# A change to a kernel

A Trainium2 kernel in Tile for eight cores. Each change is traced through the code before it is run; then its result is given, and at the end why.

## The inputs

From the reference program:

~~~python
D_MODEL = 1024
BATCH = 1
SEQ = 256
DEPTH = 1
D_MIX = D_MODEL
ATTN_WIDTH = D_MIX // 2
CONV_WIDTH = D_MIX - ATTN_WIDTH
N_HEADS = 8
HEAD_DIM = ATTN_WIDTH // N_HEADS
CONV_KERNEL = 31
MOBA_BLOCK = 256
MOBA_TOPK = 3
Q_CHUNK = 64
ROPE_THETA = 10000.0
D_FF = -(-8 * D_MODEL // (3 * 256)) * 256
EPS = 1e-6
D_IN = 3 * ATTN_WIDTH + 2 * CONV_WIDTH
kernel_name = "hymba_conformer_moba_swiglu"
_drawn_inputs = setup_float32
def setup_float32(seed: int = 0) -> dict:
    key = jax.random.key(0)
    ks = jax.random.split(key, 16)
    f32 = jnp.float32
    L = DEPTH
    def nrm(k, shape, scale):
        return jax.random.normal(k, shape, f32) * scale
    return {
        "x": jax.random.normal(ks[0], (BATCH, SEQ, D_MODEL), f32),
        "norm1_g": 1.0 + nrm(ks[1], (L, D_MODEL), 0.02),
        "w_in": nrm(ks[2], (L, D_MODEL, D_IN), D_MODEL ** -0.5),
        "glu_b": nrm(ks[3], (L, 2 * CONV_WIDTH), 0.02),
        "q_norm_g": 1.0 + nrm(ks[4], (L, HEAD_DIM), 0.02),
        "k_norm_g": 1.0 + nrm(ks[5], (L, HEAD_DIM), 0.02),
        "dw_w": nrm(ks[6], (L, CONV_KERNEL, CONV_WIDTH), CONV_KERNEL ** -0.5),
        "dw_b": nrm(ks[7], (L, CONV_WIDTH), 0.02),
        "conv_ln_g": 1.0 + nrm(ks[8], (L, CONV_WIDTH), 0.02),
        "conv_ln_b": nrm(ks[9], (L, CONV_WIDTH), 0.02),
        "w_out": nrm(ks[10], (L, D_MIX, D_MODEL), D_MIX ** -0.5),
        "norm2_g": 1.0 + nrm(ks[11], (L, D_MODEL), 0.02),
        "w_gate": nrm(ks[12], (L, D_MODEL, D_FF), D_MODEL ** -0.5),
        "w_up": nrm(ks[13], (L, D_MODEL, D_FF), D_MODEL ** -0.5),
        "w_down": nrm(ks[14], (L, D_FF, D_MODEL), D_FF ** -0.5),
    }
def setup_float32(seed=0):
    import zlib
    import numpy as np
    out = dict(_drawn_inputs(seed))
    spreads = {}
    factors = {'norm1_g': 4.977,
     'glu_b': 6.43,
     'q_norm_g': 8.0,
     'k_norm_g': 8.0,
     'dw_b': 9.299,
     'conv_ln_g': 19.186,
     'conv_ln_b': 19.161,
     'norm2_g': 4.096}
    for name, (base, spread) in spreads.items():
        noise = np.random.default_rng([zlib.crc32(name.encode()), seed]).standard_normal(out[name].shape)
        drawn = base * np.exp(spread * noise) if base else spread * noise
        out[name] = __import__('jax').numpy.asarray(drawn.astype(out[name].dtype))
    for name, factor in factors.items():
        out[name] = (out[name] * factor).astype(out[name].dtype)
    return out
def setup_inputs():
    return {k: jnp.asarray(v).astype(jnp.bfloat16) for k, v in setup_float32(0).items()}
~~~

## The kernel

This version passes the check below.

~~~python
import numpy as np
from concourse import mybir
import concourse.bass as bass
F32 = mybir.dt.float32
BF = mybir.dt.bfloat16
ALU = mybir.AluOpType
ACTF = mybir.ActivationFunctionType
AX = mybir.AxisListType
G = [list(range(8))]
ALLAX = ("core_a", "core_b", "hbm")
def input_shard_spec():
    return {
        "w_out": (None, None, ALLAX),
        "w_gate": (None, None, ALLAX),
        "w_up": (None, None, ALLAX),
        "w_down": (None, None, ALLAX),
        "dw_w": (None, None, ALLAX),
        "dw_b": (None, ALLAX),
        "conv_ln_g": (None, ALLAX),
        "conv_ln_b": (None, ALLAX),
        "norm2_g": (None, ALLAX),
    }
def _consts():
    pos = np.arange(256, dtype=np.float32)
    inv = (10000.0 ** (-np.arange(0, 64, 2, dtype=np.float32) / 64)).astype(np.float32)
    ang = pos[:, None] * inv[None, :]
    cos, sin = np.cos(ang), np.sin(ang)
    tab = np.stack([cos, -sin, sin], 1).reshape(2, 128, 3, 32).transpose(1, 0, 2, 3)
    return tab.reshape(128, 192)
def kernel(tc, ins, outs):
    nc = tc.nc
    cs_d = nc.inline_tensor(_consts(), name="c_cs")
    x = ins["x"][0]
    out = outs[0][0]
    w_in = ins["w_in"][0]
    sync = mybir.DependencyInfo(mybir.DependencyClass.Sync, mybir.DependencyReason.DATA)
    def after(later, earlier):
        tc.add_manual_dep(later.ins, earlier.ins.name, sync, reason="load placement")
    with tc.sbuf_pool(name="sb", bufs=1) as sb, tc.psum_pool(name="ps", bufs=1) as ps, \
            nc.allow_non_contiguous_dma(reason="column slices"):
        T = lambda shape, dt, name: sb.tile(shape, dt, name=name)
        def P(shape, dt, name, tag):
            return ps.tile(shape, dt, name=name, tag=tag, bufs=4 if tag == "mm" else 2)
        stg = T([128, 8, 4], F32, "stg")
        SP = ((0, 64), (64, 64), (128, 128))
        mix = [T([128, 8, n], BF, f"mix{q}") for q, (_, n) in enumerate(SP)]
        h2 = [T([128, 8, 128], BF, f"h2_{t}") for t in range(2)]
        s2g = [T([128, 8, 1], F32, f"s2g{t}") for t in range(2)]
        ag = [[T([128, w, 128], BF, f"ag{t}{f}") for f, w in enumerate((8, 8, 6))] for t in range(2)]
        y = [T([128, 8, 128], BF, f"y{t}") for t in range(2)]
        shared = [stg] + s2g + mix + h2 + ag[0] + ag[1] + y
        xh = [T([128, 2, 512], BF, f"xh{c}") for c in range(2)]
        g1n = T([8, 128], BF, "g1n")
        win = [T([128, 8, 64], BF, f"win{b}") for b in range(5)]
        cs = T([128, 192], F32, "cs")
        gqk = T([128, 2, 64], BF, "gqk")
        dwn = T([31, 64], BF, "dwn")
        glun = T([2, 64], BF, "glun")
        dwbn = T([1, 64], BF, "dwbn")
        lnn = T([2, 64], BF, "lnn")
        g2n = T([1, 128], BF, "g2n")
        x_own = T([128, 2, 128], BF, "x_own")
        wout = T([128, 8, 128], BF, "wout")
        wg = T([128, 8, 352], BF, "wg")
        wu = T([128, 8, 352], BF, "wu")
        wd = T([128, 22, 128], BF, "wd")
        xr = x.rearrange("(t p) f -> p t f", p=128)
        wv = w_in.rearrange("(k p) (b f) -> p k b f", p=128, f=512)
        with tc.manual_schedule(), \
                tc.collective(replica_groups=G, shared_outs=[t[:] for t in shared], sems=14) as cc:
            sem_st, *sem_q, sem_y0, sem_ya, sem_y1 = cc.sems
            sem_m, sem_h, sem_s, sem_f = sem_q[0:3], sem_q[3:5], sem_q[5:3:-1], sem_q[6:10]
            def loads(items):
                done, todo, group = {}, [], []
                for k, (eng, tile, o, i) in enumerate(items):
                    if not isinstance(eng, tuple):
                        if group:
                            done[(s, 16 * len(group))] = group
                        s, group = tc.alloc_semaphore(f"ld_{tile.name}"), []
                    group.append(tile[:])
                    todo.append((eng[0] if isinstance(eng, tuple) else eng, o, i, s))
                done[(s, 16 * len(group))] = group
                with tc.tile_critical(done=done):
                    for eng, o, i, s in todo:
                        eng.dma_start(out=o, in_=i).then_inc(s, 16)
            def gather(dst, src, sem, pattern="R p f -> S p R f", **sizes):
                inc = cc.remote_dma_broadcast_einops(dst, src, remote_sem=sem, repeat=pattern, strict_dest=False,
                                                      sizes=sizes or None)
                cc.wait_inc(sem, inc, acquire=[dst])
            dum = T([128, 512], BF, "dum")
            nc.vector.memset(dum[:], 0.0)
            junk = T([1, 4], F32, "junk")
            nc.scalar.preload_act_table(ACTF.Exp)
            nc.scalar.dma_start(out=g1n[:], in_=ins["norm1_g"][0].rearrange("(k f) -> k f", f=128))
            for c in range(2):
                nc.sync.dma_start(out=xh[c][:], in_=xr[:, :, c * 512:(c + 1) * 512])
            nc.sync.dma_start(out=dwn[:], in_=ins["dw_w"][0])
            apid = nc.scalar.partition_id()
            for b in (4, 3):
                nc.scalar.dma_start(out=win[b][:], in_=wv[:, :, b, bass.ds(apid * 64, 64)])
            spid = nc.sync.partition_id()
            glu2 = ins["glu_b"][0].rearrange("(u f) -> u f", u=2)[:, bass.ds(spid * 64, 64)]
            wl = [(nc.sync, win[b], win[b][:], wv[:, :, b, bass.ds(spid * 64, 64)]) for b in range(3)]
            nc.sync.dma_start(out=glun[:], in_=glu2)
            nc.sync.dma_start(out=win[0][:], in_=wv[:, :, 0, bass.ds(spid * 64, 64)])
            loads(wl[1:2] + [((nc.sync,), dwbn, dwbn[:], ins["dw_b"][:, :])] + wl[2:3])
            nc.sync.dma_start(out=g2n[:], in_=ins["norm2_g"][:, :])
            for i, n in enumerate(("conv_ln_g", "conv_ln_b")):
                nc.sync.dma_start(out=lnn[i:i + 1, :], in_=ins[n][:, :])
            onesf = T([128, 128], F32, "ones")
            nc.gpsimd.memset(onesf[:], 1.0)
            ident = T([128, 128], BF, "ident")
            nc.gpsimd.affine_select(out=ident[:], in_=onesf[:], pattern=[[-1, 128]], compare_op=ALU.is_equal,
                                    fill=0.0, base=0, channel_multiplier=1)
            nc.gpsimd.dma_start(out=cs[:], in_=cs_d[:, :])
            for i, n in enumerate(("q_norm_g", "k_norm_g")):
                nc.gpsimd.dma_start(out=gqk[:, i, :], in_=ins[n][0].partition_broadcast(128))
            mask = T([128, 256], BF, "mask")
            nc.vector.memset(mask[:], 0.0)
            nc.gpsimd.affine_select(out=mask[:, 128:256], in_=mask[:, 0:128], pattern=[[-1, 128]],
                                    compare_op=ALU.is_ge, fill=-1e30, base=0, channel_multiplier=1)
            hsh = T([128, 288], BF, "hsh")
            nc.vector.memset(hsh[:, 0:30], 0.0)
            nc.vector.memset(hsh[:, 285:288], 0.0)
            mhalf = T([128, 4], F32, "mhalf")
            nc.vector.memset(mhalf[:], -0.5)
            onecb = T([128, 1], BF, "onecb")
            nc.vector.memset(onecb[:], 1.0)
            onesr = T([1, 128], BF, "onesr")
            nc.vector.memset(onesr[:], 1.0)
            identf = T([128, 128], F32, "identf")
            nc.vector.tensor_copy(identf[:], ident[:])
            ident2 = T([128, 64], BF, "ident2")
            for h in range(2):
                hs = slice(64 * h, 64 * h + 64)
                nc.vector.tensor_copy(ident2[hs, :], ident[hs, hs])
            part512 = T([128, 64], F32, "part512")
            nc.vector.memset(part512[:], 1.0 / 512)
            eps8 = T([128, 8], F32, "eps8")
            nc.vector.memset(eps8[:], 1e-6 / 8)
            warm = [0]
            def dummies(n, wp=None, tag="sm"):
                if wp is None:
                    warm[0] += 1
                    wp = P([128, 512], F32, f"warm{warm[0]}", tag)[:]
                for _ in range(n):
                    nc.tensor.matmul(wp, lhsT=dum[:, 0:128], rhs=dum[:], start=True, stop=True)
            nc.sync.dma_start(out=x_own[:], in_=xr[:, :, bass.ds(spid * 128, 128)])
            wov = ins["w_out"][0].rearrange("(s r p) f -> s p r f", s=2, p=64)
            for s in range(2):
                nc.sync.dma_start(out=wout[64 * s:64 * s + 64], in_=wov[s])
            wgv = ins["w_gate"][0].rearrange("(k p) f -> p k f", p=128)
            wuv = ins["w_up"][0].rearrange("(k p) f -> p k f", p=128)
            nc.sync.dma_start(out=wg[:, 0:4], in_=wgv[:, 0:4])
            w0 = P([128, 512], F32, "w0", "mm")[:]
            dummies(5, w0)
            ssx = T([128, 2, 2], F32, "ssx")
            sqj = T([128, 2, 512], BF, "sqj")
            sqk = T([128, 2, 512], BF, "sqk")
            def squares(c):
                nc.scalar.activation(out=sqj[:, c], in_=xh[c][:, 0, :], func=ACTF.Square, scale=1.0 / 32,
                                     accum_out=ssx[:, 0, c:c + 1])
                nc.vector.scalar_tensor_tensor(out=sqk[:, c], in0=xh[c][:, 1, :], scalar=1.0 / 1024, in1=xh[c][:, 1, :],
                                               op0=ALU.mult, op1=ALU.mult, accum_out=ssx[:, 1, c:c + 1])
            g1p = P([128, 8], BF, "g1p", "sm")
            nc.tensor.transpose(g1p[:], g1n[:], ident[0:8, 0:8])
            sc1 = T([128, 8], F32, "sc1")
            xgT = T([128, 8, 256], BF, "xgT")
            xts = {}
            def xT(k):
                xts[k] = P([128, 2, 128], BF, f"xt{k}", {2: "sm", 3: "mm", 4: "mm", 5: "mm", 7: "sm"}.get(k, "xt"))[:]
                for t in range(2):
                    nc.tensor.transpose(xts[k][:, t, :], xh[k // 4][:, t, (k % 4) * 128:(k % 4) * 128 + 128], ident[:])
            def xev(k, eng):
                src = xts[k].rearrange("p t f -> p (t f)")
                if eng == "v":
                    nc.vector.tensor_scalar(out=xgT[:, k, :], in0=src, scalar1=sc1[:, k:k + 1], scalar2=None,
                                            op0=ALU.mult)
                else:
                    nc.scalar.activation(out=xgT[:, k, :], in_=src, func=ACTF.Copy, scale=sc1[:, k:k + 1])
            v1t = P([128, 16], F32, "v1t", "sm")
            v1p = v1t[:]
            squares(0)
            nc.vector.tensor_copy(sc1[:], g1p[:])
            xT(0)
            dummies(1, w0)
            xT(1)
            xT(2)
            xev(0, "v")
            squares(1)
            xT(3)
            xev(1, "v")
            msx = T([128, 2], F32, "msx")
            nc.vector.scalar_tensor_tensor(out=msx[:], in0=ssx[:, :, 0], scalar=1e-6, in1=ssx[:, :, 1], op0=ALU.add,
                                           op1=ALU.add)
            rsx = T([128, 2], F32, "rsx")
            nc.gpsimd.tensor_tensor(out=rsx[:], in0=msx[:], in1=mhalf[:, 0:2], op=ALU.pow)
            xT(4)
            xT(5)
            for h in range(2):
                hs = slice(64 * h, 64 * h + 64)
                nc.tensor.matmul(v1t[hs, :], lhsT=dwn[:], rhs=ident[0:31, h:h + 31:2], start=True, stop=True)
            sc2 = T([128, 16], F32, "sc2")
            xev(2, "s")
            xev(3, "s")
            nc.vector.tensor_copy(sc2[:], v1p)
            dg = T([128, 16, 64], BF, "dg")
            nc.gpsimd.tensor_tensor(out=dg[:], in0=ident2[:].unsqueeze(1).to_broadcast([128, 16, 64]),
                                    in1=sc2[:].unsqueeze(2).to_broadcast([128, 16, 64]), op=ALU.mult)
            xT(6)
            xT(7)
            xev(4, "v")
            xev(5, "s")
            xev(6, "v")
            xev(7, "s")
            rbp = P([128, 128], F32, "rbp", "sm")
            rbc = T([128, 128], F32, "rbc")
            ga = {u: P([128, 128], F32, f"ga{u}", "mm")[:] for u in (4, 3)}
            for u in (4, 3):
                for k in range(8):
                    for t in range(2):
                        nc.tensor.matmul(ga[u][64 * t:64 * t + 64, :], lhsT=win[u][:, k, :],
                                         rhs=xgT[:, k, t * 128:(t + 1) * 128], start=(k == 0), stop=(k == 7))
                if u == 4:
                    for t in range(2):
                        nc.tensor.matmul(rbp[64 * t:64 * t + 64, :], lhsT=rsx[:, t:t + 1].to_broadcast([128, 64]),
                                         rhs=identf[:], start=True, stop=True)
                    v1q = P([128, 2], F32, "v1q", "sm")
                    for h in range(2):
                        nc.tensor.matmul(v1q[64 * h:64 * h + 64, :], lhsT=glun[:], rhs=ident[0:2, 0:2], start=True,
                                         stop=True)
            nc.vector.tensor_copy(rbc[:], rbp[:])
            glc = T([128, 2], F32, "glc")
            nc.scalar.mul(glc[:], v1q[:], 0.5)
            hgg, hglua = glc[:, 1:2], glc[:, 0:1]
            gsv = T([128, 128], F32, "gsv")
            nc.vector.tensor_tensor(out=gsv[:], in0=ga[4], in1=rbc[:], op=ALU.mult)
            th = T([128, 128], F32, "th")
            nc.scalar.activation(out=th[:], in_=gsv[:], func=ACTF.Tanh, scale=0.5, bias=hgg)
            asv = T([128, 128], F32, "asv")
            nc.vector.tensor_tensor(out=asv[:], in0=ga[3], in1=rbc[:], op=ALU.mult)
            as2 = T([128, 128], F32, "as2")
            nc.vector.tensor_scalar(out=as2[:], in0=asv[:], scalar1=0.5, scalar2=hglua, op0=ALU.mult, op1=ALU.add)
            for t, o in ((0, 30), (1, 157)):
                hs = slice(64 * t, 64 * t + 64)
                nc.vector.scalar_tensor_tensor(out=hsh[hs, o:o + 128], in0=th[hs], scalar=1.0, in1=as2[hs],
                                               op0=ALU.add, op1=ALU.mult)
            nc.vector.tensor_copy(hsh[64:128, 29:157], hsh[0:64, 30:158])
            nc.vector.tensor_copy(hsh[0:64, 158:286], hsh[64:128, 157:285])
            At = T([128, 2, 4, 32], F32, "At")
            Bt = T([128, 2, 2, 2, 32], F32, "Bt")
            tabs = cs[:, 0:192].rearrange("p (t c d) -> p t c d", t=2, c=3)
            g4 = gqk.rearrange("p i (s d) -> p (i s) d", s=2)
            nc.gpsimd.tensor_tensor(out=At[:], in0=tabs[:, :, 0, :].unsqueeze(2).to_broadcast([128, 2, 4, 32]),
                                    in1=g4.unsqueeze(1).to_broadcast([128, 2, 4, 32]), op=ALU.mult)
            for s in range(2):
                nc.gpsimd.tensor_tensor(out=Bt[:, :, :, s, :],
                                        in0=tabs[:, :, 1 + s, :].unsqueeze(2).to_broadcast([128, 2, 2, 32]),
                                        in1=gqk[:, :, 32 - 32 * s:64 - 32 * s].unsqueeze(1).to_broadcast([128, 2, 2, 32]),
                                        op=ALU.mult)
            qk = P([128, 2, 2, 64], F32, "qk", "mm")[:]
            for i in range(2):
                for t in range(2):
                    for k in range(8):
                        nc.tensor.matmul(qk[:, t, i, :], lhsT=xgT[:, k, t * 128:(t + 1) * 128], rhs=win[i][:, k, :],
                                         start=(k == 0), stop=(k == 7))
            v2p = P([128, 4], F32, "v2p", "sm")
            nc.tensor.matmul(v2p[64:128, 0:2], lhsT=lnn[:], rhs=ident[0:2, 0:2], start=True, stop=True)
            nc.tensor.matmul(v2p[:, 3:4], lhsT=g2n[:], rhs=ident[0:1, 0:1], start=True, stop=True)
            cv = [P([128, 64], F32, f"cv{t}", "xt")[:] for t in range(2)]
            for t in range(2):
                nc.tensor.matmul(cv[t], lhsT=onesr[:], rhs=dwbn[:], start=True, stop=False)
                for j in range(16):
                    nc.tensor.matmul(cv[t], lhsT=hsh[:, 2 * j + 128 * t:2 * j + 128 * t + 128], rhs=dg[:, j, :],
                                     start=False, stop=(j == 15))
            sq2 = T([128, 4, 64], F32, "sq2")
            nc.scalar.activation(out=sq2[:], in_=qk.rearrange("p t i d -> p (t i) d"), func=ACTF.Square)
            ssq = T([128, 2, 2], F32, "ssq")
            nc.vector.tensor_reduce(out=ssq[:].rearrange("p i t -> p t i"),
                                    in_=sq2[:].rearrange("p (t i) d -> p t i d", t=2), axis=AX.X, op=ALU.add)
            m1 = T([128, 2, 2, 64], F32, "m1")
            nc.vector.tensor_tensor(out=m1[:].rearrange("p t i d -> p t (i d)"),
                                    in0=qk.rearrange("p t i d -> p t (i d)"),
                                    in1=At[:].rearrange("p t a d -> p t (a d)"), op=ALU.mult)
            y4 = T([128, 2, 2], F32, "y4")
            nc.vector.scalar_tensor_tensor(out=y4[:], in0=msx[:].unsqueeze(1).to_broadcast([128, 2, 2]), scalar=64e-6,
                                           in1=ssq[:], op0=ALU.mult, op1=ALU.add)
            m2 = T([128, 2, 2, 2, 32], F32, "m2")
            qkh = qk.rearrange("p t i (s d) -> p t i s d", s=2)
            for s_ in range(2):
                nc.vector.tensor_tensor(out=m2[:, :, :, s_, :], in0=qkh[:, :, :, 1 - s_, :], in1=Bt[:, :, :, s_, :],
                                        op=ALU.mult)
            r4 = T([128, 2, 2], F32, "r4")
            nc.gpsimd.tensor_tensor(out=r4[:, 1, :], in0=y4[:, 1, :], in1=mhalf[:, 0:2], op=ALU.pow)
            rk = T([128, 2, 64], F32, "rk")
            qkb = T([128, 2, 2, 64], BF, "qkb")
            m2f = m2[:].rearrange("p t i s d -> p t i (s d)")
            nc.gpsimd.tensor_tensor(out=rk[:], in0=m1[:, :, 1, :], in1=m2f[:, :, 1, :], op=ALU.add)
            nc.gpsimd.tensor_tensor(out=r4[:, 0, :], in0=y4[:, 0, :], in1=mhalf[:, 2:4], op=ALU.pow)
            hln = T([128, 2], F32, "hln")
            nc.scalar.mul(hln[64:128, :], v2p[64:128, 0:2], 0.5)
            g2 = T([128, 1], F32, "g2")
            nc.scalar.copy(g2[:], v2p[:, 3:4])
            s4 = T([128, 2, 2], F32, "s4")
            csq = T([128, 2, 64], F32, "csq")
            cvs = T([128, 2, 64], F32, "cvs")
            for t in range(2):
                nc.vector.scalar_tensor_tensor(out=cvs[:, t, :], in0=cv[t], scalar=1.0, in1=part512[:], op0=ALU.mult,
                                               op1=ALU.mult, accum_out=s4[:, 0, t:t + 1])
                if t == 0:
                    nc.vector.tensor_tensor(out=qkb[:, :, 0, :], in0=m1[:, :, 0, :], in1=m2f[:, :, 0, :], op=ALU.add)
                sti = nc.vector.scalar_tensor_tensor(out=csq[:, t, :], in0=cvs[:, t, :], scalar=512.0, in1=cvs[:, t, :],
                                               op0=ALU.mult, op1=ALU.mult, accum_out=s4[:, 1, t:t + 1])
            v_ps = P([128, 2, 64], F32, "v_ps", "mm")
            for t in range(2):
                for k in range(8):
                    nc.tensor.matmul(v_ps[:, t, :], lhsT=xgT[:, k, t * 128:(t + 1) * 128], rhs=win[2][:, k, :],
                                     start=(k == 0), stop=(k == 7))
            gather(stg[:], s4[:].rearrange("p a t -> p (a t)"), sem_st)
            ld = nc.sync.dma_start(out=wg[:, 4:8], in_=wgv[:, 4:8])
            after(ld, sti)
            nc.sync.dma_start(out=wu[:, 0:4], in_=wuv[:, 0:4])
            nc.sync.dma_start(out=wu[:, 4:8], in_=wuv[:, 4:8])
            wdv = ins["w_down"][0].rearrange("(p j) f -> p j f", j=22)
            for t in range(2):
                nc.vector.tensor_scalar(out=qkb[:, t, 1, :], in0=rk[:, t, :], scalar1=r4[:, 1, t:t + 1], scalar2=8.0,
                                        op0=ALU.mult, op1=ALU.mult)
            v_sb = T([128, 2, 64], BF, "v_sb")
            def v_scale(t):
                nc.scalar.activation(out=v_sb[:, t, :], in_=v_ps[:, t, :], func=ACTF.Copy, scale=rsx[:, t:t + 1])
            qkT = [T([64, 256], BF, f"qkT{i}") for i in range(2)]
            s_ps = [P([128, 256], F32, f"s{t}", "mm") for t in range(2)]
            for i in range(2):
                tq = P([64, 256], BF, f"tq{i}", "sm")
                for t in range(2):
                    nc.tensor.transpose(tq[:, t * 128:(t + 1) * 128], qkb[:, t, i, :], ident[:])
                nc.scalar.copy(qkT[i][:], tq[:])
                if i == 0:
                    v_scale(0)
            v_scale(1)
            for t in range(2):
                n = 128 * (t + 1)
                nc.tensor.matmul(s_ps[t][:, 0:n], lhsT=ident[:], rhs=mask[:, 256 - n:256], start=True, stop=False)
            for t in range(2):
                n = 128 * (t + 1)
                nc.tensor.matmul(s_ps[t][:, 0:n], lhsT=qkT[0][:, t * 128:(t + 1) * 128], rhs=qkT[1][:, 0:n],
                                 start=False, stop=True)
            dummies(4, tag="mm")
            nm = T([128, 2], F32, "nm")
            bs = T([128, 2], F32, "bs")
            smx = T([128, 2], F32, "smx")
            rc = T([128, 2], F32, "rc")
            pe = T([128, 3, 128], BF, "pe")
            pev = lambda tl, t: tl[:, t:2 * t + 1, :].rearrange("p b f -> p (b f)")
            def rowmax(t):
                nc.vector.tensor_reduce(out=nm[:, t:t + 1], in_=s_ps[t][:, 0:128 * (t + 1)], axis=AX.X, op=ALU.max,
                                        negate=True)
            def expo(t):
                nc.vector.tensor_tensor(out=bs[:, t:t + 1], in0=nm[:, t:t + 1], in1=r4[:, 0, t:t + 1], op=ALU.mult)
                nc.scalar.activation(out=pev(pe, t), in_=s_ps[t][:, 0:128 * (t + 1)], func=ACTF.Exp,
                                     scale=r4[:, 0, t:t + 1], bias=bs[:, t:t + 1], accum_out=smx[:, t:t + 1])
            mus = T([128, 4], F32, "mus")
            nv = T([128, 2], F32, "nv")
            ve = T([128, 2], F32, "ve")
            rl = T([128, 2], F32, "rl")
            nc.vector.tensor_reduce(out=mus[:], in_=stg[:].rearrange("p r a -> p a r"), axis=AX.X, op=ALU.add)
            nc.vector.tensor_tensor(out=nv[:], in0=mus[:, 0:2], in1=mus[:, 0:2], op=ALU.mult)
            nc.vector.scalar_tensor_tensor(out=ve[:], in0=mus[:, 2:4], scalar=1e-6, in1=nv[:], op0=ALU.add,
                                           op1=ALU.subtract)
            nc.gpsimd.tensor_tensor(out=rl[:], in0=ve[:], in1=mhalf[:, 0:2], op=ALU.pow)
            for t in range(2):
                rowmax(t)
                expo(t)
            z = T([128, 2, 64], BF, "z")
            zA, zB = ([P([128, 128], F32, f"z{n}{t}", ("sm", "xt")[t]) for t in range(2)] for n in "AB")
            drc = T([128, 2, 128], BF, "drc")
            pt = T([128, 3, 128], BF, "pt")
            tz = T([128, 2, 128], F32, "tz")
            yh = T([128, 2, 128], F32, "yh")
            co = T([128, 2, 128], BF, "co")
            at_sb = T([64, 2, 128], BF, "at_sb")
            H = slice(64, 128)
            def zT(t):
                for zz in (zA, zB):
                    nc.tensor.matmul(zz[t][64:128, :], lhsT=z[:, t, :], rhs=ident[:], start=True, stop=True)
            def tanh(t):
                nc.scalar.activation(out=tz[H, t, :], in_=zA[t][H, :], func=ACTF.Tanh, scale=hln[H, 0:1],
                                     bias=hln[H, 1:2])
            def affine(t):
                nc.vector.tensor_scalar(out=yh[H, t, :], in0=zB[t][H, :], scalar1=hln[H, 0:1], scalar2=hln[H, 1:2],
                                        op0=ALU.mult, op1=ALU.add)
            def conv_out(t):
                return nc.vector.scalar_tensor_tensor(out=co[H, t, :], in0=tz[H, t, :], scalar=1.0, in1=yh[H, t, :],
                                                      op0=ALU.add, op1=ALU.mult)
            def recip(t):
                nc.vector.reciprocal(rc[:, t:t + 1], smx[:, t:t + 1])
            def recip_diag(t):
                nc.vector.tensor_scalar(out=drc[:, t, :], in0=ident[:], scalar1=rc[:, t:t + 1], scalar2=None,
                                        op0=ALU.mult)
            def probs(t):
                ptp = P([128, t + 1, 128], F32, f"ptp{t}", "mm")
                for b in range(t + 1):
                    nc.tensor.matmul(ptp[:, b, :], lhsT=pe[:, t + b, :], rhs=drc[:, t, :], start=True, stop=True)
                return ptp
            def norm(t):
                nc.vector.tensor_scalar(out=z[:, t, :], in0=cv[t], scalar1=mus[:, t:t + 1],
                                        scalar2=rl[:, t:t + 1], op0=ALU.subtract, op1=ALU.mult)
            norm(0)
            zT(0)
            recip(0)
            recip_diag(0)
            ptp0 = probs(0)
            tanh(0)
            norm(1)
            recip(1)
            zT(1)
            affine(0)
            nc.scalar.copy(pt[:, 0:1, :], ptp0[:])
            nc.scalar.mul(drc[:, 1, :], ident[:], rc[:, 1:2])
            conv_out(0)
            at0 = P([64, 128], F32, "attn0", "mm")[:]
            nc.tensor.matmul(at0, lhsT=v_sb[:, 0, :], rhs=pt[:, 0, :], start=True, stop=True)
            tanh(1)
            ptp1 = probs(1)
            dummies(1, tag="mm")
            nc.vector.tensor_copy(at_sb[:, 0, :], at0)
            nc.scalar.copy(pt[:, 1:3, :], ptp1[:])
            affine(1)
            conv_out(1)
            at1 = P([64, 128], F32, "attn1", "mm")[:]
            nc.tensor.matmul(at1, lhsT=v_sb[:, 0, :], rhs=pt[:, 1, :], start=True, stop=False)
            nc.tensor.matmul(at1, lhsT=v_sb[:, 1, :], rhs=pt[:, 2, :], start=False, stop=True)
            nc.vector.tensor_copy(at_sb[:, 1, :], at1)
            def pos(tile, q):
                p0, n = SP[q]
                return tile[:, p0 // 128, p0 % 128:p0 % 128 + n]
            def mix_send(q, conv):
                src = pos(co[H] if conv else at_sb, q)
                inc = cc.remote_dma_broadcast_einops(mix[q][H if conv else slice(0, 64)], src, remote_sem=sem_m[q],
                                                     repeat="R p f -> S p R f", strict_dest=False)
                if not conv:
                    cc.wait_inc(sem_m[q], 2 * inc, acquire=[mix[q][:]])
            mix_send(0, True)
            mix_send(1, True)
            mix_send(0, False)
            mix_send(1, False)
            mix_send(2, True)
            mix_send(2, False)
            nc.scalar.activation(out=junk[:, 1:2], in_=tz[64:65, 1, 0:1], func=ACTF.Silu)
            x2g = T([128, 2, 128], BF, "x2g")
            x2s = T([128, 2, 128], BF, "x2s")
            x2b = T([128, 2, 128], BF, "x2b")
            xo = [P([128, n], F32, f"xo{q}", "mm")[:] for q, (_, n) in enumerate(SP)]
            s2 = T([128, 2], F32, "s2")
            def part(q):
                p0, n = SP[q]
                return slice(p0 % 128, p0 % 128 + n), p0 // 128
            def norm2(t):
                sp2 = P([128, 1], F32, f"sp2{t}", "sm")
                nc.tensor.matmul(sp2[:], lhsT=x2s[:, t, :], rhs=onecb[:], start=True, stop=True)
                op = nc.scalar.copy(s2[:, t:t + 1], sp2[:])
                inc = cc.remote_dma_broadcast_einops(s2g[t][:], s2[:, t:t + 1], remote_sem=sem_s[t],
                                                     repeat="R p f -> S p R f", strict_dest=False)
                cc.wait_inc(sem_s[t], (1 + t) * inc, acquire=[s2g[t][:]] + [h2[1][:]] * t)
                return op
            x2n = T([128, 2, 128], F32, "x2n")
            def project(q):
                nc.tensor.matmul(xo[q], lhsT=x_own[:, part(q)[1], :], rhs=ident[:, part(q)[0]], start=True, stop=False)
                for r in range(8):
                    nc.tensor.matmul(xo[q], lhsT=wout[:, r, :], rhs=mix[q][:, r, :], start=False, stop=(r == 7))
                nc.vector.tensor_scalar(out=pos(x2g, q), in0=xo[q], scalar1=g2[:], scalar2=None, op0=ALU.mult)
                half = part(q)[1]
                sem = sem_h[half]
                inc = cc.remote_dma_broadcast_einops(h2[half][:, :, part(q)[0]], pos(x2g, q), remote_sem=sem,
                                                     repeat="R p f -> S p R f", strict_dest=False)
                if q == 1:
                    cc.wait_inc(sem, 2 * inc, acquire=[h2[half][:]])
                nc.scalar.activation(out=pos(x2s, q), in_=xo[q], func=ACTF.Square)
            project(0)
            project(1)
            dummies(2)
            s2i = norm2(0)
            ld = nc.sync.dma_start(out=wd[:, 0:8], in_=wdv[:, 0:8])
            after(ld, s2i)
            for q in range(2):
                nc.scalar.copy(pos(x2b, q), xo[q])
            project(2)
            nc.scalar.copy(pos(x2b, 2), xo[2])
            def residual(t):
                xn = P([128, 128], F32, f"xn{t}", "mm" if t else "sm")
                nc.tensor.matmul(xn[:], lhsT=x2b[:, t, :], rhs=ident[:], start=True, stop=True)
                nc.scalar.copy(x2n[:, t, :], xn[:])
            FF = ((0, 8), (8, 8), (16, 6))
            gup, agi = {}, {}
            sil = T([128, 2, 352], F32, "sil")
            act = T([128, 2, 352], BF, "act")
            actT = T([128, 2, 3, 128], BF, "actT")
            wq = [w.rearrange("p k (q j) -> p k q j", j=22) for w in (wg, wu)]
            r2 = T([128, 2], F32, "r2")
            def gu(t, c, a, mid=None):
                j0, w = FF[c]
                gup[t, c, a] = P([128, 512], F32, f"gu{t}{c}{a}", "mm" if c else "xt")[:, 0:16 * w].rearrange(
                    "p (q j) -> p q j", j=w)
                for r in range(8):
                    nc.tensor.matmul(gup[t, c, a], lhsT=h2[t][:, r, :], rhs=wq[a][:, r, :, j0:j0 + w],
                                     start=(r == 0), stop=(r == 7))
                    if r == 5 and mid:
                        mid()
            def piece(t, f):
                j0, w = FF[f]
                fs = slice(16 * j0, 16 * (j0 + w))
                o, a = (v[:, t, fs].rearrange("p (q j) -> p q j", j=w) for v in (sil, act))
                nc.scalar.activation(out=o, in_=gup[t, f, 0], func=ACTF.Silu, scale=r2[:, t:t + 1])
                nc.vector.scalar_tensor_tensor(out=a, in0=gup[t, f, 1], scalar=r2[:, t:t + 1],
                                               in1=o, op0=ALU.mult, op1=ALU.mult)
            def turn(t, f):
                j0, w = FF[f]
                m = 16 * w
                tp = P([128, 128], BF, f"tp{t}{f}", "sm")
                nc.tensor.transpose(tp[0:m, :], act[:, t, 16 * j0:16 * (j0 + w)], ident[:])
                nc.vector.tensor_copy(actT[0:m, t, f, :], tp[0:m, :])
                sem = sem_f[0] if t == 0 else sem_f[1 + f]
                agi[sem] = agi.get(sem, 0) + cc.remote_dma_broadcast_einops(
                    ag[t][f][:], actT[0:m, t, f, :], remote_sem=sem, repeat="R (q j) f -> S (R q) j f",
                    sizes=dict(q=16, j=w), strict_dest=False)
                if (t, f) == (0, 2):
                    cc.wait_inc(sem, agi[sem], acquire=[a[:] for a in ag[0]])
                elif t == 1:
                    cc.wait_inc(sem, agi[sem], acquire=[ag[t][f][:]])
            def down(t, f, mid=None):
                if f == 0:
                    dn[t] = P([128, 128], F32, f"dn{t}", "xt")[:]
                j0, w = FF[f]
                for j in range(w):
                    if j == 3 and mid:
                        mid()
                    nc.tensor.matmul(dn[t], lhsT=ag[t][f][:, j, :], rhs=wd[:, j0 + j, :], start=(j0 + j == 0),
                                     stop=(j0 + j == 21))
            dn = {}
            ob = T([128, 2, 128], BF, "ob")
            ms2 = T([128, 2], F32, "ms2")
            ms8 = T([128, 2, 8], F32, "ms8")
            def row_scale(t):
                nc.vector.scalar_tensor_tensor(out=ms8[:, t, :], in0=s2g[t][:].rearrange("p r o -> p (r o)"),
                                               scalar=1.0 / 1024, in1=eps8[:], op0=ALU.mult, op1=ALU.add,
                                               accum_out=ms2[:, t:t + 1])
                nc.gpsimd.tensor_tensor(out=r2[:, t:t + 1], in0=ms2[:, t:t + 1], in1=mhalf[:, 0:1], op=ALU.pow)
            def late():
                s2i = norm2(1)
                for j0, j1 in ((8, 16), (16, 22)):
                    ld = nc.sync.dma_start(out=wd[:, j0:j1], in_=wdv[:, j0:j1])
                    after(ld, s2i)
            residual(0)
            row_scale(0)
            gu(0, 0, 0)
            gu(0, 0, 1, late)
            piece(0, 0)
            row_scale(1)
            gu(0, 1, 0)
            gu(0, 1, 1)
            piece(0, 1)
            gu(0, 2, 0, lambda: turn(0, 0))
            gu(0, 2, 1)
            turn(0, 1)
            piece(0, 2)
            gu(1, 0, 0)
            gu(1, 0, 1, lambda: turn(0, 2))
            piece(1, 0)
            gu(1, 1, 0)
            gu(1, 1, 1, lambda: turn(1, 0))
            piece(1, 1)
            gu(1, 2, 0)
            gu(1, 2, 1)
            turn(1, 1)
            piece(1, 2)
            down(0, 0)
            down(0, 1, lambda: turn(1, 2))
            residual(1)
            down(0, 2)
            nc.vector.tensor_tensor(out=ob[:, 0, :], in0=dn[0], in1=x2n[:, 0, :], op=ALU.add)
            gather(y[0][:], ob[:, 0, :], sem_y0)
            nc.sync.dma_start(out=out[0:128, :], in_=y[0][:].rearrange("p r f -> p (r f)"))
            for f in range(3):
                down(1, f)
            nc.vector.tensor_tensor(out=ob[:, 1, :], in0=dn[1], in1=x2n[:, 1, :], op=ALU.add)
            for u, sem in enumerate((sem_ya, sem_y1)):
                us = slice(64 * u, 64 * u + 64)
                gather(y[1][us], ob[us, 1, :], sem)
            for u in range(2):
                us = slice(64 * u, 64 * u + 64)
                (nc.sync if u else nc.gpsimd).dma_start(out=out[128 + 64 * u:192 + 64 * u, :], in_=y[1][us].rearrange("p r f -> p (r f)"))
~~~

## The check

Each version is built for the chip and then run in the instruction-level simulator with its race detector on. The run must end, and the outputs must be finite and agree with the reference within bounds. A version can fail by a data race, a semaphore race, a deadlock, NaN or inf, wrong values, a read of memory that it has not written, or a refusal by the build. The simulator fills memory that was never written with NaN and refuses most reads of bytes that still belong to an earlier tile. Tile gives a tile its slot at its first write; tiles of one tag take their slots in the order in which the code first writes them, while other ready work may be reordered; a deadlock over slots is found when the kernel is built.

## Change 1, to the kernel above

~~~diff
--- before.py
+++ after.py
@@ -41,7 +41,7 @@
         T = lambda shape, dt, name: sb.tile(shape, dt, name=name)
         def P(shape, dt, name, tag):
             return ps.tile(shape, dt, name=name, tag=tag, bufs=4 if tag == "mm" else 2)
-        stg = T([128, 8, 4], F32, "stg")
+        stg = T([128, 9, 4], F32, "stg")
         SP = ((0, 64), (64, 64), (128, 128))
         mix = [T([128, 8, n], BF, f"mix{q}") for q, (_, n) in enumerate(SP)]
         h2 = [T([128, 8, 128], BF, f"h2_{t}") for t in range(2)]
@@ -122,6 +122,8 @@
             hsh = T([128, 288], BF, "hsh")
             nc.vector.memset(hsh[:, 0:30], 0.0)
             nc.vector.memset(hsh[:, 285:288], 0.0)
+            nc.vector.memset(stg[:, 8, 0:2], 0.0)
+            nc.vector.memset(stg[:, 8, 2:4], 1e-6)
             mhalf = T([128, 4], F32, "mhalf")
             nc.vector.memset(mhalf[:], -0.5)
             onecb = T([128, 1], BF, "onecb")
@@ -278,13 +280,13 @@
             ssq = T([128, 2, 2], F32, "ssq")
             nc.vector.tensor_reduce(out=ssq[:].rearrange("p i t -> p t i"),
                                     in_=sq2[:].rearrange("p (t i) d -> p t i d", t=2), axis=AX.X, op=ALU.add)
+            y4 = T([128, 2, 2], F32, "y4")
+            nc.vector.scalar_tensor_tensor(out=y4[:], in0=msx[:].unsqueeze(1).to_broadcast([128, 2, 2]), scalar=64e-6,
+                                           in1=ssq[:], op0=ALU.mult, op1=ALU.add)
             m1 = T([128, 2, 2, 64], F32, "m1")
             nc.vector.tensor_tensor(out=m1[:].rearrange("p t i d -> p t (i d)"),
                                     in0=qk.rearrange("p t i d -> p t (i d)"),
                                     in1=At[:].rearrange("p t a d -> p t (a d)"), op=ALU.mult)
-            y4 = T([128, 2, 2], F32, "y4")
-            nc.vector.scalar_tensor_tensor(out=y4[:], in0=msx[:].unsqueeze(1).to_broadcast([128, 2, 2]), scalar=64e-6,
-                                           in1=ssq[:], op0=ALU.mult, op1=ALU.add)
             m2 = T([128, 2, 2, 2, 32], F32, "m2")
             qkh = qk.rearrange("p t i (s d) -> p t i s d", s=2)
             for s_ in range(2):
@@ -309,14 +311,14 @@
                                                op1=ALU.mult, accum_out=s4[:, 0, t:t + 1])
                 if t == 0:
                     nc.vector.tensor_tensor(out=qkb[:, :, 0, :], in0=m1[:, :, 0, :], in1=m2f[:, :, 0, :], op=ALU.add)
-                sti = nc.vector.scalar_tensor_tensor(out=csq[:, t, :], in0=cvs[:, t, :], scalar=512.0, in1=cvs[:, t, :],
-                                               op0=ALU.mult, op1=ALU.mult, accum_out=s4[:, 1, t:t + 1])
+                sti = nc.scalar.activation(out=csq[:, t, :], in_=cv[t], func=ACTF.Square, scale=512.0 ** -0.5,
+                                           accum_out=s4[:, 1, t:t + 1])
             v_ps = P([128, 2, 64], F32, "v_ps", "mm")
             for t in range(2):
                 for k in range(8):
                     nc.tensor.matmul(v_ps[:, t, :], lhsT=xgT[:, k, t * 128:(t + 1) * 128], rhs=win[2][:, k, :],
                                      start=(k == 0), stop=(k == 7))
-            gather(stg[:], s4[:].rearrange("p a t -> p (a t)"), sem_st)
+            gather(stg[:, 0:8], s4[:].rearrange("p a t -> p (a t)"), sem_st)
             ld = nc.sync.dma_start(out=wg[:, 4:8], in_=wgv[:, 4:8])
             after(ld, sti)
             nc.sync.dma_start(out=wu[:, 0:4], in_=wuv[:, 0:4])
@@ -345,7 +347,7 @@
                 n = 128 * (t + 1)
                 nc.tensor.matmul(s_ps[t][:, 0:n], lhsT=qkT[0][:, t * 128:(t + 1) * 128], rhs=qkT[1][:, 0:n],
                                  start=False, stop=True)
-            dummies(4, tag="mm")
+            dummies(3, tag="mm")
             nm = T([128, 2], F32, "nm")
             bs = T([128, 2], F32, "bs")
             smx = T([128, 2], F32, "smx")
@@ -355,22 +357,21 @@
             def rowmax(t):
                 nc.vector.tensor_reduce(out=nm[:, t:t + 1], in_=s_ps[t][:, 0:128 * (t + 1)], axis=AX.X, op=ALU.max,
                                         negate=True)
+            def bias(t):
+                (nc.gpsimd if t else nc.vector).tensor_tensor(out=bs[:, t:t + 1], in0=nm[:, t:t + 1],
+                                                              in1=r4[:, 0, t:t + 1], op=ALU.mult)
             def expo(t):
-                nc.vector.tensor_tensor(out=bs[:, t:t + 1], in0=nm[:, t:t + 1], in1=r4[:, 0, t:t + 1], op=ALU.mult)
                 nc.scalar.activation(out=pev(pe, t), in_=s_ps[t][:, 0:128 * (t + 1)], func=ACTF.Exp,
                                      scale=r4[:, 0, t:t + 1], bias=bs[:, t:t + 1], accum_out=smx[:, t:t + 1])
             mus = T([128, 4], F32, "mus")
-            nv = T([128, 2], F32, "nv")
             ve = T([128, 2], F32, "ve")
             rl = T([128, 2], F32, "rl")
             nc.vector.tensor_reduce(out=mus[:], in_=stg[:].rearrange("p r a -> p a r"), axis=AX.X, op=ALU.add)
-            nc.vector.tensor_tensor(out=nv[:], in0=mus[:, 0:2], in1=mus[:, 0:2], op=ALU.mult)
-            nc.vector.scalar_tensor_tensor(out=ve[:], in0=mus[:, 2:4], scalar=1e-6, in1=nv[:], op0=ALU.add,
-                                           op1=ALU.subtract)
-            nc.gpsimd.tensor_tensor(out=rl[:], in0=ve[:], in1=mhalf[:, 0:2], op=ALU.pow)
-            for t in range(2):
-                rowmax(t)
-                expo(t)
+            for t in range(2):
+                nc.vector.scalar_tensor_tensor(out=ve[:, t:t + 1], in0=mus[:, t:t + 1], scalar=mus[:, t:t + 1],
+                                               in1=mus[:, 2 + t:3 + t], op0=ALU.mult, op1=ALU.subtract, reverse1=True)
+            for t in range(2):
+                nc.gpsimd.tensor_tensor(out=rl[:, t:t + 1], in0=ve[:, t:t + 1], in1=mhalf[:, 0:1], op=ALU.pow)
             z = T([128, 2, 64], BF, "z")
             zA, zB = ([P([128, 128], F32, f"z{n}{t}", ("sm", "xt")[t]) for t in range(2)] for n in "AB")
             drc = T([128, 2, 128], BF, "drc")
@@ -405,21 +406,28 @@
             def norm(t):
                 nc.vector.tensor_scalar(out=z[:, t, :], in0=cv[t], scalar1=mus[:, t:t + 1],
                                         scalar2=rl[:, t:t + 1], op0=ALU.subtract, op1=ALU.mult)
+            rowmax(0)
+            bias(0)
+            expo(0)
+            rowmax(1)
+            bias(1)
+            expo(1)
             norm(0)
             zT(0)
             recip(0)
             recip_diag(0)
             ptp0 = probs(0)
+            dummies(1, tag="mm")
             tanh(0)
+            affine(0)
+            recip(1)
             norm(1)
-            recip(1)
-            zT(1)
-            affine(0)
             nc.scalar.copy(pt[:, 0:1, :], ptp0[:])
             nc.scalar.mul(drc[:, 1, :], ident[:], rc[:, 1:2])
             conv_out(0)
             at0 = P([64, 128], F32, "attn0", "mm")[:]
             nc.tensor.matmul(at0, lhsT=v_sb[:, 0, :], rhs=pt[:, 0, :], start=True, stop=True)
+            zT(1)
             tanh(1)
             ptp1 = probs(1)
             dummies(1, tag="mm")
@@ -427,6 +435,12 @@
             nc.scalar.copy(pt[:, 1:3, :], ptp1[:])
             affine(1)
             conv_out(1)
+            def part(q):
+                p0, n = SP[q]
+                return slice(p0 % 128, p0 % 128 + n), p0 // 128
+            xo = [P([128, n], F32, f"xo{q}", ("sm", "sm", "mm")[q])[:] for q, (_, n) in enumerate(SP)]
+            for q in range(3):
+                nc.tensor.matmul(xo[q], lhsT=x_own[:, part(q)[1], :], rhs=ident[:, part(q)[0]], start=True, stop=False)
             at1 = P([64, 128], F32, "attn1", "mm")[:]
             nc.tensor.matmul(at1, lhsT=v_sb[:, 0, :], rhs=pt[:, 1, :], start=True, stop=False)
             nc.tensor.matmul(at1, lhsT=v_sb[:, 1, :], rhs=pt[:, 2, :], start=False, stop=True)
@@ -441,8 +455,8 @@
                 if not conv:
                     cc.wait_inc(sem_m[q], 2 * inc, acquire=[mix[q][:]])
             mix_send(0, True)
+            mix_send(0, False)
             mix_send(1, True)
-            mix_send(0, False)
             mix_send(1, False)
             mix_send(2, True)
             mix_send(2, False)
@@ -450,11 +464,7 @@
             x2g = T([128, 2, 128], BF, "x2g")
             x2s = T([128, 2, 128], BF, "x2s")
             x2b = T([128, 2, 128], BF, "x2b")
-            xo = [P([128, n], F32, f"xo{q}", "mm")[:] for q, (_, n) in enumerate(SP)]
             s2 = T([128, 2], F32, "s2")
-            def part(q):
-                p0, n = SP[q]
-                return slice(p0 % 128, p0 % 128 + n), p0 // 128
             def norm2(t):
                 sp2 = P([128, 1], F32, f"sp2{t}", "sm")
                 nc.tensor.matmul(sp2[:], lhsT=x2s[:, t, :], rhs=onecb[:], start=True, stop=True)
@@ -465,7 +475,6 @@
                 return op
             x2n = T([128, 2, 128], F32, "x2n")
             def project(q):
-                nc.tensor.matmul(xo[q], lhsT=x_own[:, part(q)[1], :], rhs=ident[:, part(q)[0]], start=True, stop=False)
                 for r in range(8):
                     nc.tensor.matmul(xo[q], lhsT=wout[:, r, :], rhs=mix[q][:, r, :], start=False, stop=(r == 7))
                 nc.vector.tensor_scalar(out=pos(x2g, q), in0=xo[q], scalar1=g2[:], scalar2=None, op0=ALU.mult)
~~~

### Trace

1. The hunks in order.
- `stg` grows from `[128, 8, 4]` to `[128, 9, 4]`, 16 bytes per partition more.
- Two vector memsets fill `stg[:, 8, 0:2]` with 0 and `stg[:, 8, 2:4]` with 1e-6.
- `y4` moves ahead of `m1` on the vector engine.
- `sti` becomes a ScalarE Square of `cv[t]` with `accum_out=s4[:, 1, t:t + 1]`.
- The gather targets `stg[:, 0:8]`.
- `dummies(4)` becomes `dummies(3)`.
- `bias(t)` is split from `expo`, with t=1 on gpsimd.
- `nv` goes; `ve` and `rl` are formed per column.
- rowmax, bias and expo move after the rl work; affine(0), recip(1) and zT(1) shift, and a dummy in tag mm is added after `probs(0)`.
- `xo` moves before at1, with tags `("sm", "sm", "mm")`, and its first matmuls (`x_own`) are hoisted out of `project`.
- The sends `mix_send(1, True)` and `mix_send(0, False)` swap.

2. Does `stg` row 8 have a writer, and is the sum right? The gather sends `p (a t)`, so columns 0 and 1 are means and 2 and 3 are second moments. The reduce over nine rows adds 0 to the means and 1e-6 to the moments. Remote writes land in rows 0 to 7, the memsets in row 8, so the bytes are disjoint. The reduce on the vector engine follows both memsets, and Tile orders it after the acquire of `stg[:, 0:8]`. All 36 floats have a writer.

3. Statistics. Old value: sum of (cv/512)·512·(cv/512) = sum cv²/512. New: Square(cv·512^-0.5) = cv²/512. Equal. `cv[t]` in PSUM is read by VectorE for `cvs` and by ScalarE for Square. The Trainium skill's PSUM page says that even two reads on one bank × quadrant collide, but Tile serializes two engines on the same bank of a tensor. `after(ld, sti)` now names a ScalarE instruction, and a Sync dependency covers that.

4. `ve`: in0 = mus_t, scalar = mus_t, op0 mult gives mu². With `reverse1=True` the subtract is in1 − mu² = (E2 + 1e-6) − mu². Column `2 + t` is the moment of the same t. Without the reversal it would be negative, so the flag carries the sign; the printed lines do not show its definition. `rl` per column uses `mhalf[:, 0:1]`, all SBUF on gpsimd. Legal.

5. `bias(1)` on gpsimd reads `nm[:, 1:2]` and `r4[:, 0, 1:2]`, both SBUF, both written before: `rowmax(1)` precedes it and r4 row 0 was filled earlier. `expo(1)` follows. No PSUM operand reaches gpsimd. The y4 move only puts a consumer of `ssq` and `msx` earlier; both exist by then.

6. Tag mm, four slots, in first-write order: ga4, ga3, qk, v_ps, s0, s1, warm, ptp0, warm, at0, ptp1, warm, xo2, at1. Reuse needs v_ps freed by `v_scale`, and s0 and s1 by rowmax and expo, all earlier in the code. ptp0 is freed by the `pt[:, 0:1, :]` copy, at0 by the `at_sb` copy. From there xo2 stays live until `x2b` for q=2, and at1 needs one of the other three. This closes; the later gu tiles of tag mm come after the x2b copy.

7. Tag xt, from cv0 on: cv0, cv1, then zA1, zB1 at `zT(1)`. `norm(0)` and `norm(1)` are the last reads of cv and come before `zT(1)`; the Squares come earlier still. gu00 tiles take these after `tanh(1)` and `affine(1)`. Closed.

8. Tag sm, two slots, from tq0 on: tq0, tq1, zA0, zB0, then the new xo0, xo1. zA0 is last read by `tanh(0)`, zB0 by `affine(0)`, both before the hoisted matmuls, so xo0 and xo1 get slots. Both slots are now held by open accumulation groups. Do xo0 and xo1 let go in time for the next sm tile?

9. The next first write to sm is `dummies(2)`, whose default is `tag="sm"`, after `project(1)`. Readers of xo0: the tensor_scalar to x2g, the Square to x2s, and `nc.scalar.copy(pos(x2b, q), xo[q])`. That copy stands in the loop `for q in range(2)`, after `norm2(0)`. Likewise for xo1. So the warm tile needs a slot whose release depends on an x2b copy written later in the code.

10. Following the cycle in program order. PE: project(0), project(1), the dummies matmul (waits for an sm slot), then the sp20 matmul of `norm2(0)`. ACT: Squares for 0 and 1, then `nc.scalar.copy(s2[:, 0:1], sp2[:])`, then the x2b copies. The s2 copy waits for the sp20 matmul, which is behind the dummies on PE. The dummies wait for the release of xo0 or xo1, which needs an x2b copy, which is behind the s2 copy on ACT. A closed ring. Even without the dummies, sp20 itself needs an sm slot, so the ring holds through it alone.

11. Can the ring be opened? In the former version all xo were in mm, so the dummies and sp20 found free sm slots. Here, the x2b copies need only xo0 and xo1 complete, so a scheduler free to lift them above the s2 copy on ACT would escape. The body runs under `tc.manual_schedule()`, whose body is not printed; the placement of `mid` callbacks inside `gu` points to the written order being kept. Under that order nothing releases a slot.

12. Other places. The hoisted start matmuls read `x_own` and `ident`, loaded long before; start on xo0, xo1, xo2 falls in three banks, so no other group's bits are cleared. The `project` matmuls go on with start=False in those banks. `part` is defined before its use. The mix_send swap touches separate `sem_m[q]`, each with its own two increments. `recip(1)` precedes `drc[:, 1, :]`. Nothing there fails.

13. Weighing: arithmetic, operands and semaphores close. The slot ring in sm, between the dummies or sp20 on PE and the x2b copies on ACT, stands on the printed order and would be met at the build. The escape is only reordering of the x2b copies on ACT. The forecast is a deadlock over PSUM slots.

Verdict before the run: it deadlocks (chance of passing: 24 in 100).

### Result

The version deadlocked.

~~~text
concourse.bass_interp.DeadlockException: Deadlock detected!
Tile warm4_582 (needed by I-583, InstMatmult from kernel.py::149) is waiting for a slot of tag 'sm' of pool 'ps' (bufs=2); all of that tag's slots are held by xo0_534, xo1_535.
If the tiles on a line above must be live at the same time, raise bufs= for their tag or give some of them another tag.
Core 0, ins I-584, InstMatmult from kernel.py::149 deadlocked waiting for instruction I-583, InstMatmult from kernel.py::149 to start in instruction I-584
Core 0, ins I-586, InstMatmult from kernel.py::470 deadlocked waiting for instruction I-584, InstMatmult from kernel.py::149 to start in instruction I-586
Core 0, ins I-586, InstMatmult from kernel.py::470 deadlocked waiting for instruction I-583, InstMatmult from kernel.py::149 to start in instruction I-586
Core 0, ins I-587, InstTensorCopy from kernel.py::471 deadlocked waiting for instruction I-586, InstMatmult from kernel.py::470 to complete in instruction I-587
Core 0, ins I-587, InstTensorCopy from kernel.py::471 deadlocked waiting for instruction I-583, InstMatmult from kernel.py::149 to start in instruction I-587
Core 0, ins I-588, InstRemoteDMABroadcastHostgenTriggerAnt from kernel.py::472 deadlocked waiting for instruction I-587, InstTensorCopy from kernel.py::471 to complete in instruction I-588
Core 0, ins I-589, InstRemoteWaitInc from kernel.py::474 deadlocked waiting for instruction I-588, InstRemoteDMABroadcastHostgenTriggerAnt from kernel.py::472 to complete in instruction I-589
Core 0, ins I-590, InstDMACopy from kernel.py::492 deadlocked waiting for instruction I-587, InstTensorCopy from kernel.py::471 to complete in instruction I-590
Core 0, ins I-591, InstTensorCopy from kernel.py::495 deadlocked waiting for instruction I-587, InstTensorCopy from kernel.py::471 to start in instruction I-591
Core 0, ins I-592, InstTensorCopy from kernel.py::495 deadlocke
~~~

## Trying a fix

Steps 9 and 10 found it: warm4, from `dummies(2)`, wants tag sm (bufs=2), held by xo0 and xo1; the sp20 matmul (I-586) queues behind. Moving xo0 and xo1 back to mm keeps the hoist and lets `norm2(0)` precede the x2b copies. The message is cut.

~~~diff
--- before.py
+++ after.py
@@ -439,5 +439,5 @@
                 p0, n = SP[q]
                 return slice(p0 % 128, p0 % 128 + n), p0 // 128
-            xo = [P([128, n], F32, f"xo{q}", ("sm", "sm", "mm")[q])[:] for q, (_, n) in enumerate(SP)]
+            xo = [P([128, n], F32, f"xo{q}", "mm")[:] for q, (_, n) in enumerate(SP)]
             for q in range(3):
                 nc.tensor.matmul(xo[q], lhsT=x_own[:, part(q)[1], :], rhs=ident[:, part(q)[0]], start=True, stop=False)
~~~

Tag sm then holds only zA0 and zB0 before warm4 and sp20, all released by earlier code. Tag mm holds xo0, xo1, xo2 and at1: exactly four slots, freed by the at0 copy, the ptp1 copy and the finished dummies, all written earlier. The next mm tile, gu010, can take at1's slot. PSUM stays at eight banks. The remaining risk is a hidden fault, chiefly the meaning of `reverse1=True`, never reached by values. Chance of passing: 88 in 100.

The patched version passed the check.

The run confirms the tag change: the version passes, which also puts the `reverse1=True` line through the value check; it was not run on a chip. The patch removes the ring: neither `sm` slot waits for an x2b copy. It gives up the `sm` placement of xo0 and xo1 and keeps the hoisted `x_own` matmuls and the new send order. Moving the x2b copies ahead of `dummies(2)` is another place to mend, not run.

## Why change 1 failed

The rule: a tag has a fixed number of slots, and a tile holds its slot until its last access, read or write, has finished. With all of a tag's slots held, a later first write under it waits for a last access that frees one, and if each such access waits in turn on that write, through data or its engine's order, neither can run. In the passing kernel the three xo tiles sat in `mm`, so both `sm` slots came free before the same `dummies(2)` and `norm2(0)`.

On a chip. The build stops while the instructions are being ordered, so no program exists and nothing reaches a chip.

The trace in hindsight. The forecast was right, and by the real cause; steps 8 to 10 decided it.

Two statements are false. Step 1: "rowmax, bias and expo move after the rl work" — rowmax and expo already stood after the `rl` pow; they move below the helper definitions. Step 6 lists mm "in first-write order" from ga4, but w0, xt3, xt4 and xt5 are written in `mm` before it.

Step 11 left open whether the x2b copies could be lifted, and guessed from the `mid` callbacks because the scheduler's body is not printed. I-591, an x2b copy by its place in the code, waits for I-587 to start, which settles that for this build. Step 4 took `reverse1` from its name; the patched version leaves that line unchanged and passes.

To carry over. When a change moves long-lived PSUM tiles to another tag, find each tile's last reader and every later first write under that tag. If such a write comes before those readers in the kept order, all slots are held, and the last reader of each tile that holds one waits on that write through data or its engine's order, the build deadlocks.
